# A change to a kernel

A Trainium2 kernel in Tile. Each change is traced through the code before it is run; then its result is given, and at the end why.

## The inputs

From the reference program:

~~~python
D_MODEL = 1024
BATCH = 1
SEQ = 256
DEPTH = 2
DEC_BATCH = 1
DEC_SEQ = 32
PAST_LEN = 512
CHUNK = 64
QBLK = 128
D_MIX = D_MODEL
A_WIDTH = D_MIX // 2
A_HEAD_DIM = 64
A_HEADS = A_WIDTH // (2 * A_HEAD_DIM)
A_VDIM = 2 * A_HEAD_DIM
ATTN_SCALE = A_HEAD_DIM ** -0.5
B_WIDTH = D_MIX // 4
POOL_WINDOWS = (2, 4, 8, 16)
N_POOL_GROUPS = len(POOL_WINDOWS)
POOL_GROUP = B_WIDTH // N_POOL_GROUPS
POOL_HIST = max(POOL_WINDOWS) - 1
C_WIDTH = D_MIX // 4
CONV_W = 3
D_FF = 2816
ROPE_THETA = 10000.0
EPS = 1e-6
NEG_INF = -1e30
D_IN = 3 * A_WIDTH + B_WIDTH + 3 * C_WIDTH
SPLITS = [A_WIDTH, 2 * A_WIDTH, 3 * A_WIDTH, 3 * A_WIDTH + B_WIDTH,
          3 * A_WIDTH + B_WIDTH + C_WIDTH, 3 * A_WIDTH + B_WIDTH + 2 * C_WIDTH]
kernel_name = 'hybrid_stream_diffattn_pool_conv_step'
F32 = jnp.float32
_drawn_inputs = setup_inputs
def setup_inputs(seed: int = 0) -> dict:
    key = jax.random.key(seed)
    ks = jax.random.split(key, 32)
    def nrm(k, shape, s):
        return jax.random.normal(k, shape, F32) * s
    def gain(k, shape):
        return 1.0 + 0.1 * jax.random.normal(k, shape, F32)
    return {
        'x_prompt': nrm(ks[0], (BATCH, SEQ, D_MODEL), 1.0),
        'x_sample': nrm(ks[1], (DEC_BATCH, DEC_SEQ, D_MODEL), 1.0),
        'cache_k': nrm(ks[2], (DEPTH, DEC_BATCH, PAST_LEN, A_HEADS, 2 * A_HEAD_DIM), 1.0),
        'cache_v': nrm(ks[3], (DEPTH, DEC_BATCH, PAST_LEN, A_HEADS, A_VDIM), 1.0),
        'state_pool': nrm(ks[4], (DEPTH, DEC_BATCH, POOL_HIST, B_WIDTH), 1.0),
        'state_conv': nrm(ks[5], (DEPTH, DEC_BATCH, CONV_W - 1, C_WIDTH), 1.0),
        'norm_ffn1': gain(ks[6], (DEPTH, D_MODEL)),
        'ffn1_gate': nrm(ks[7], (DEPTH, D_MODEL, D_FF), D_MODEL ** -0.5),
        'ffn1_up': nrm(ks[8], (DEPTH, D_MODEL, D_FF), D_MODEL ** -0.5),
        'ffn1_down': nrm(ks[9], (DEPTH, D_FF, D_MODEL), D_FF ** -0.5),
        'norm_mix': gain(ks[10], (DEPTH, D_MODEL)),
        'w_in': nrm(ks[11], (DEPTH, D_MODEL, D_IN), D_MODEL ** -0.5),
        'lambda_q1': nrm(ks[12], (DEPTH, A_HEAD_DIM), 0.1),
        'lambda_k1': nrm(ks[13], (DEPTH, A_HEAD_DIM), 0.1),
        'lambda_q2': nrm(ks[14], (DEPTH, A_HEAD_DIM), 0.1),
        'lambda_k2': nrm(ks[15], (DEPTH, A_HEAD_DIM), 0.1),
        'subln': gain(ks[16], (DEPTH, A_VDIM)),
        'pool_w': nrm(ks[17], (DEPTH, N_POOL_GROUPS, POOL_GROUP, POOL_GROUP), POOL_GROUP ** -0.5),
        'pool_scale': gain(ks[18], (DEPTH, B_WIDTH)),
        'conv_w': nrm(ks[19], (DEPTH, CONV_W, C_WIDTH), CONV_W ** -0.5),
        'w_out': nrm(ks[20], (DEPTH, D_MIX, D_MODEL), D_MIX ** -0.5),
        'norm_ffn2': gain(ks[21], (DEPTH, D_MODEL)),
        'ffn2_gate': nrm(ks[22], (DEPTH, D_MODEL, D_FF), D_MODEL ** -0.5),
        'ffn2_up': nrm(ks[23], (DEPTH, D_MODEL, D_FF), D_MODEL ** -0.5),
        'ffn2_down': nrm(ks[24], (DEPTH, D_FF, D_MODEL), D_FF ** -0.5),
        'final_norm': gain(ks[25], (D_MODEL,)),
    }
def setup_inputs(seed=0):
    import zlib
    import numpy as np
    out = dict(_drawn_inputs(seed))
    spreads = {}
    factors = {}
    for name, (base, spread) in spreads.items():
        noise = np.random.default_rng([zlib.crc32(name.encode()), seed]).standard_normal(out[name].shape)
        drawn = base * np.exp(spread * noise) if base else spread * noise
        out[name] = __import__('jax').numpy.asarray(drawn.astype(out[name].dtype))
    for name, factor in factors.items():
        out[name] = (out[name] * factor).astype(out[name].dtype)
    return out
~~~

## The kernel

This version passes the check below. Parts that the changes do not touch are left out, as marked.

~~~python
import math
from contextlib import ExitStack
import numpy as np
import concourse.bass as bass
import concourse.tile as tile
from concourse import mybir
from concourse.masks import make_identity
F32 = mybir.dt.float32
F32R = mybir.dt.float32r
I32 = mybir.dt.int32
AF = mybir.ActivationFunctionType
ALU = mybir.AluOpType
AX = mybir.AxisListType
ET = mybir.EngineType
PSUM = bass.MemoryType.PSUM
P = 128
D = 1024
KD = D // P
SEQ = 256
DEC = 32
T = SEQ + DEC
PAST = 512
DEPTH = 2
DFF = 2816
KF = DFF // P
H = 4
HD = 64
HIST = 15
EPS = 1e-6
NEG = -1e30
CH = 2048
WARM = 10
SPLIT = 4
WINDOWS = (2, 4, 8, 16)
IN_ORDER = [0, 4, 1, 5, 8, 9, 2, 6, 10, 11, 3, 7, 14, 15, 12, 18, 13, 19, 16, 17]
NG = 7 * KD
C_SUB = NG
C_PSC = C_SUB + DEPTH
C_CW = C_PSC + 2 * DEPTH
C_SP = C_CW + 6 * DEPTH
C_SC = C_SP + 2 * DEPTH * HIST
NPAR = C_SC + 2 * DEPTH * 2
K_COS = 0
K_SIN = T
K_COR = 2 * T
K_INVW = K_COR + 32
K_UP = K_INVW + 2
NCON = K_UP + 1
def tile_step(ctx, tc, xT, w_gu, w_dn, w_in, w_out, par, con, lamv, ck, cvp, pw,
              yT, kT_o, vT_o, pool_o, conv_o):
    nc = tc.nc
    V, S, G, PE = nc.vector, nc.scalar, nc.gpsimd, nc.tensor
    const = ctx.enter_context(tc.tile_pool(name="const", bufs=1))
    xp = ctx.enter_context(tc.tile_pool(name="xp", bufs=1))
    raws = ctx.enter_context(tc.tile_pool(name="raws", bufs=3))
    wsp = ctx.enter_context(tc.tile_pool(name="wsp", bufs=5))
    tmp = ctx.enter_context(tc.tile_pool(name="tmp", bufs=2))
    ps_a = ctx.enter_context(tc.tile_pool(name="ps_a", bufs=4, space=PSUM))
    ps_s = ctx.enter_context(tc.tile_pool(name="ps_s", bufs=1, space=PSUM))
    ps_t = ctx.enter_context(tc.tile_pool(name="ps_t", bufs=2, space=PSUM))
# ... lines 61 to 70 left out
    def load_to(n):
        while pos[0] <= min(n, len(chunks) - 1):
            t = raws.tile([P, CH], F32, tag="raw", name="raw")
            i = pos[0]
            if i == 1:
                for a in range(2):
                    nc.sync.dma_start(t[:, a * 1024:(a + 1) * 1024], chunks[i][:, a * 1024:(a + 1) * 1024])
            elif i > 1:
                nc.sync.dma_start(t, chunks[i])
            raw[i] = t
            pos[0] += 1
    def split_to(n, hook=None):
        while pos[1] <= min(n, len(chunks) - 1):
# ... lines 84 to 87 left out
            for a in range(2):
                wh = wsp.tile([P, 8, P], F32R, tag="wh", name="wh")
                wl = wsp.tile([P, 8, P], F32R, tag="wl", name="wl")
                st = 2 if i == 0 else 4 if i == 1 else 8
                for b in range(0, 8, st):
                    if hook is not None:
                        hook((8 * a + b) // st)
                    src, sl = r3[:, 8 * a + b:8 * a + b + st, :], slice(b, b + st)
                    S.activation(wh[:, sl, :], src, AF.Copy)
                    V.tensor_tensor(wl[:, sl, :], src, wh[:, sl, :].bitcast(F32), ALU.subtract)
                pieces.append((wh, wl))
            whl[i] = pieces
            pos[1] += 1
    cur = [0]
    def next_chunk():
        i = cur[0]
        cur[0] += 1
        load_to(i + 3)
        split_to(i + 1)
        return whl.pop(i)
    ones = const.tile([P, P], F32, tag="ones", name="ones")
    V.memset(ones, 1.0)
    act0 = const.tile([P, 1], F32, tag="act0", name="act0")
    S.activation(act0, ones[:, 0:1], AF.Exp)
    par_t = const.tile([P, NPAR], F32, tag="par", name="par")
    nc.gpsimd.dma_start(par_t, par)
    lam_in = const.tile([1, DEPTH * 4, HD], F32, tag="lam_in", name="lam_in")
    nc.gpsimd.dma_start(lam_in, lamv)
    load_to(0)
    xall = xp.tile([P, KD, T], F32, tag="x", name="xall")
    xs = [xall[:, k, :] for k in range(KD)]
    for a, b in ((0, 1), (1, 2), (2, 4), (4, 6), (6, 8)):
# ... lines 120 to 122 left out
    con_t = const.tile([P, NCON], F32, tag="con", name="con")
    nc.sync.dma_start(con_t, con)
    pw_t = const.tile([P, DEPTH * 2, P], F32, tag="pw", name="pw_t")
    nc.sync.dma_start(pw_t, pw)
    def warm_up(n):
        warm = ps_a.tile([P, 512], F32, tag="acc", name="warm")
        for _ in range(n):
            PE.matmul(warm[:, 0:P], ones, ones, start=True, stop=True)
    warm_up(WARM)
    ident = const.tile([P, P], F32, tag="ident", name="ident")
    make_identity(nc, ident)
    mhalf = const.tile([P, 3], F32, tag="mhalf", name="mhalf")
    G.memset(mhalf, -0.5)
    xh = [None] * KD
    xl = [None] * KD
    ssum = [None, None]
    pss = []
    def operands(k, g):
        gc = par_t[:, g * KD + k:g * KD + k + 1]
        xh[k] = xp.tile([P, T], F32R, tag=f"xh{k}", name=f"xh{k}")
        xl[k] = xp.tile([P, T], F32R, tag=f"xl{k}", name=f"xl{k}")
        S.activation(xh[k], xs[k], AF.Copy, scale=gc)
        V.scalar_tensor_tensor(xl[k], xs[k], gc, xh[k].bitcast(F32), ALU.mult, ALU.subtract)
    def square(k, apart=0):
        sq = tmp.tile([P, T], F32, tag=("ssum" if k == 0 else "sq"), name="sq")
        S.activation(sq, xs[k], AF.Square)
        if k == 0 or apart:
            ssum[apart] = sq
        else:
            V.tensor_tensor(ssum[0], ssum[0], sq, ALU.add)
    def square_pool(k):
        sq = tmp.tile([P, T], F32, tag=("ssum" if k == 0 else "sq"), name="sq")
        G.tensor_tensor(sq, xs[k], xs[k], ALU.mult)
        if k == 0:
            ssum[0] = sq
        else:
            G.tensor_tensor(ssum[0], ssum[0], sq, ALU.add)
    TB = ((0, 0, P), (P, 0, P), (T - P, SEQ - T + P, DEC))
    def stats_a():
        ps = ps_t.tile([P, 512], F32, tag="tp", name="ps_ss")
        for b, (t0, _, _) in enumerate(TB):
            PE.matmul(ps[:, b:b + 1], ssum[0][:, t0:t0 + P], ones[:, 0:1], start=True, stop=True)
        a = tmp.tile([P, 3], F32, tag="rs_a", name="rs_a")
        V.tensor_scalar(a, ps[:, 0:3], 1.0 / D, EPS, ALU.mult, ALU.add)
        return diag(a, False)
    def stats_last(part, pss):
        for b, (t0, _, _) in enumerate(TB):
            PE.matmul(pss[b][:, 0:1], ssum[part][:, t0:t0 + P], ones[:, 0:1], start=part == 0, stop=part == 1)
        if part == 0:
            return None
        a = tmp.tile([P, 3], F32, tag="rs_a", name="rs_a")
        for b in range(3):
            V.tensor_scalar(a[:, b:b + 1], pss[b][:, 0:1], 1.0 / D, EPS, ALU.mult, ALU.add)
        return diag(a, True)
    def diag(a, fast):
        r = tmp.tile([P, 3], F32, tag="rs_r", name="rs_r")
        G.tensor_tensor(r, a, mhalf, ALU.pow)
        dg = tmp.tile([P, T], F32, tag="rs_d", name="rs_d", bufs=1)
        for b, (_, o, n) in enumerate(TB):
            if fast and b == 1:
                S.activation(dg[:, b * P:b * P + n], ident[:, o:o + n], AF.Copy, scale=r[:, b:b + 1])
            else:
                V.tensor_scalar(dg[:, b * P:b * P + n], ident[:, o:o + n], r[:, b:b + 1], None, ALU.mult)
        return dg
    def stats_b(dg, sbuf=True):
        ps = ps_t.tile([P, 512], F32, tag="tp", name="ps_r")
        PE.matmul(ps[:, :T], ones, dg, start=True, stop=True)
        if not sbuf:
            return ps[:, :T], None
        R = tmp.tile([P, T], F32, tag="R", name="R")
        V.tensor_copy(R, ps[:, :T])
        return ps[:, :T], R
    def stats_wide():
        ps = ps_t.tile([P, 512], F32, tag="tp", name="ps_w")
        PE.matmul(ps[:, :T], ones, ssum[0], start=True, stop=True)
        a = tmp.tile([P, T], F32, tag="rs_d", name="rs_w", bufs=1)
        V.tensor_scalar(a, ps[:, :T], 1.0 / D, EPS, ALU.mult, ALU.add)
        sh = tmp.tile([P, T], I32, tag="rs_u", name="rs_u", bufs=1)
        V.tensor_scalar(sh, a.bitcast(I32), 1, None, ALU.logical_shift_right)
        y = tmp.tile([P, T], I32, tag="rs_y", name="rs_y", bufs=1)
        V.tensor_scalar(y, sh, -1.0, float(0x5f3759df), ALU.mult, ALU.add)
        w, u = y.bitcast(F32), sh.bitcast(F32)
        for it in range(3):
            V.scalar_tensor_tensor(u, w, 0.25 ** it, w, ALU.mult, ALU.mult)
            V.tensor_tensor(u, u, a, ALU.mult)
            V.scalar_tensor_tensor(w, u, 3.0, w, ALU.subtract, ALU.mult)
        R = tmp.tile([P, T], F32, tag="R", name="R")
        V.tensor_scalar(R, w, -0.125, None, ALU.mult)
        return R
    def mm3(acc, w, b, mh, ml, first, last):
        wh, wl = w[b // 8]
        b = b % 8
        PE.matmul(acc, wh[:, b, :], mh, start=first, stop=False)
        PE.matmul(acc, wl[:, b, :], mh, start=False, stop=False)
        PE.matmul(acc, wh[:, b, :], ml, start=False, stop=last)
    def acc_tile():
        return ps_a.tile([P, 512], F32, tag="acc", name="acc")
    nlam = const.tile([P, DEPTH], F32, tag="nlam", name="nlam")
    gsub = const.tile([P, DEPTH], F32, tag="gsub", name="gsub")
    def small_params():
        lp = const.tile([1, DEPTH * 2, HD], F32, tag="lam_p", name="lam_p")
        la = lam_in.rearrange("o (a b) d -> o a b d", b=2)
        V.tensor_tensor(lp, la[:, :, 0, :], la[:, :, 1, :], ALU.mult)
        ls = const.tile([1, DEPTH, 2], F32, tag="lam_s", name="lam_s")
        V.tensor_reduce(ls.rearrange("o a b -> o (a b)"), lp, AX.X, ALU.add)
        le = const.tile([1, DEPTH, 2], F32, tag="lam_e", name="lam_e")
        S.activation(le, ls, AF.Exp)
        ld = const.tile([1, DEPTH], F32, tag="lam_d", name="lam_d")
        V.tensor_tensor(ld, le[:, :, 1], le[:, :, 0], ALU.subtract)
        for l in range(DEPTH):
            li = 0.8 - 0.6 * math.exp(-0.3 * l)
            V.tensor_scalar(ld[:, l:l + 1], ld[:, l:l + 1], -li, None, ALU.add)
            V.tensor_scalar(gsub[:, l:l + 1], par_t[:, C_SUB + l:C_SUB + l + 1], 1.0 - li, None, ALU.mult)
        return ld
    def bcast_lambda(ld):
        ps = ps_t.tile([P, 512], F32, tag="tp", name="ps_l")
        PE.matmul(ps[:, 0:DEPTH], ones[0:1, :], ld, start=True, stop=True)
        V.tensor_copy(nlam, ps[:, 0:DEPTH])
    def ffn(g_next, first, last):
        with tc.tile_pool(name="hp", bufs=1) as hp:
            R = None
            hh = [hp.tile([P, T], F32R, tag=f"hh{j}", name=f"hh{j}") for j in range(KF)]
            hl = [hp.tile([P, T], F32R, tag=f"hl{j}", name=f"hl{j}") for j in range(KF)]
            def evac(j, a2):
                ag, au = a2
                t1 = tmp.tile([P, T], F32, tag="t1", name="t1")
                V.tensor_tensor(t1, ag[:, :T], R, ALU.mult)
                t2 = tmp.tile([P, T], F32, tag="t2", name="t2")
                V.tensor_tensor(t2, au[:, :T], R, ALU.mult)
                S.activation(t1, t1, AF.Silu)
                h = t2
                V.tensor_tensor(h, t1, t2, ALU.mult)
                S.activation(hh[j], h, AF.Copy)
                V.tensor_tensor(hl[j], h, hh[j].bitcast(F32), ALU.subtract)
            dg = None
            early = []
            js = 2
            for j in range(KF):
                w = next_chunk()
                if j == 2:
                    sc = ps_s.tile([P, 2, 512], F32, tag="sc", name="sc")
# ... lines 264 to 266 left out
                for k in range(KD):
# ... lines 268 to 273 left out
                    if first and (j, k) == (2, 2):
                        R = stats_b(dg)[1]
                    if not first and (j, k) == (0, 4):
                        R = stats_wide()
# ... lines 278 to 287 left out
            for m in range(KD):
                acc = acc_tile()
                for k in range(KF):
# ... lines 291 to 294 left out
                    if last and b == KD * KF - 8:
                        sc = ps_s.tile([P, 2, 512], F32, tag="sc", name="sc")
                        pss.extend([sc[:, 0, :], sc[:, 1, :], ps_t.tile([P, 512], F32, tag="tp", name="ps_l")])
# ... lines 298 to 304 left out
    def mixer(l, g_next):
        with tc.tile_pool(name="mp", bufs=1) as mp, tc.tile_pool(name="mt", bufs=2) as mt, \
                tc.manual_schedule(engines={ET.Activation, ET.DVE, ET.Pool}):
            kts = mp.tile([P, H, PAST + DEC], F32, tag="kts", name="kts")
            cvt = mp.tile([P, 4, H * P], F32, tag="cvt", name="cvt")
            vtk = mp.tile([P, 2, H * P], F32, tag="vtk", name="vtk")
            vsm = mp.tile([DEC, H * P], F32, tag="vsm", name="vsm")
            vcat = mp.tile([P, H, DEC], F32, tag="vcat", name="vcat")
            qT = [mp.tile([P, T], F32, tag=f"q{h}", name=f"q{h}") for h in range(H)]
            kT = [mp.tile([P, SEQ], F32, tag=f"k{h}", name=f"k{h}") for h in range(H)]
            mh = mp.tile([P, KD, T], F32R, tag="mh", name="mh")
            ml = mp.tile([P, KD, T], F32R, tag="ml", name="ml")
            cosR = mp.tile([P, T], F32, tag="cosR", name="cosR")
            sinR = mp.tile([P, T], F32, tag="sinR", name="sinR")
            es_t = mp.tile([P, 2, PAST + DEC], F32, tag="es", name="es_t")
            sms = mp.tile([P, 4], F32, tag="sms", name="sms")
            hcR = {}
            yc = {}
            R = [None]
# ... lines 324 to 330 left out
            LAG = 0.2
            MARGIN = 1.1
            def charge(eng, cost):
                t = max(busy[eng], stage[0]) + cost
                busy[eng] = t
                stage[1] = max(stage[1], t)
            def start(g):
                t = [clock[0] + LAG, None, g]
                tasks.append(t)
                advance(t, t[0])
                return t
            def advance(t, at):
                stage[0] = stage[1] = at
                need = next(t[2], None)
                if need is None:
                    tasks.remove(t)
                else:
                    t[0], t[1] = stage[1] + LAG + need[0], need
            def ready_at(t):
                _, res, _, dep = t[1]
                at = t[0]
                if dep is not None:
                    at = max(at, done.get(dep, never) + LAG)
                return max(at + MARGIN, min(free[res])) if res else at
            def issue(t, at):
                _, res, cost, _ = t[1]
                if res:
                    slots = free[res]
                    slots[slots.index(min(slots))] = never
                    clock[0] = max(clock[0], at) + cost
                    at = clock[0]
                advance(t, at)
            def release(res):
                slots = free[res]
                slots[slots.index(never)] = stage[1] + LAG
            def mark(key):
                done[key] = stage[1]
            def poll():
                while True:
                    todo = min(((ready_at(t), n) for n, t in enumerate(tasks)), default=(never, 0))
                    if todo[0] > clock[0]:
                        return
                    issue(tasks[todo[1]], todo[0])
            def finish_task(t):
                while t in tasks:
                    at = ready_at(t)
                    others = [(ready_at(o), n) for n, o in enumerate(tasks) if o is not t and not o[1][1]]
                    first = min(others, default=(never, 0))
                    if first[0] < at:
                        issue(tasks[first[1]], first[0])
                    else:
                        issue(t, at)
            def finish_tasks():
                while tasks:
                    at, n = min((ready_at(t), n) for n, t in enumerate(tasks))
                    assert at < never
                    issue(tasks[n], at)
            def finish_until(keys):
                while any(k not in done for k in keys):
                    at, n = min((ready_at(t), n) for n, t in enumerate(tasks))
                    assert at < never
                    issue(tasks[n], at)
                clock[0] = max([clock[0]] + [done[k] for k in keys])
            def wait(res=None, cost=0.0, dep=None):
                return (0.0, res, cost, dep)
            class Costed:
                def __init__(self, eng, name):
                    self.eng, self.name = eng, name
                def __getattr__(self, op):
                    f = getattr(self.eng, op)
                    def call(out, *a, **kw):
                        n = max(a[0].free_size() if a and hasattr(a[0], "free_size") else 0, out.free_size())
                        if self.name == "act":
                            src = a[0]
                            c = (0.05 if src.space == PSUM else 0.1) + n / 1200.0 + (0.1 if "accum_out" in kw else 0.0)
                            c += sum(0.05 for x in ("scale", "bias") if hasattr(kw.get(x), "free_size"))
                        elif self.name == "dve":
                            c = 0.07 + n / 960.0
                        elif op == "tensor_tensor":
                            c = 0.3 + 0.165 * n if n < 4 else 0.1 + n * 0.0023
                        else:
                            c = 0.15
                        charge(self.name, c)
                        return f(out, *a, **kw)
                    return call
            V, S, G = Costed(nc.vector, "dve"), Costed(nc.scalar, "act"), Costed(nc.gpsimd, "pool")
            def main(*a):
                mm3(*a)
                clock[0] += 0.369
                poll()
            splits = {}
            def split_task(i):
                r3 = raw.pop(i).rearrange("p (a b) -> p a b", b=P)
                whl[i] = []
                pos[1] = i + 1
                for a in range(2):
                    wh = wsp.tile([P, 8, P], F32R, tag="wh", name="wh")
                    wl = wsp.tile([P, 8, P], F32R, tag="wl", name="wl")
                    whl[i].append((wh, wl))
                    for b in range(0, 8, SPLIT):
                        src, sl = r3[:, 8 * a + b:8 * a + b + SPLIT, :], slice(b, b + SPLIT)
                        yield wait()
                        S.activation(wh[:, sl, :], src, AF.Copy)
                        yield wait()
                        V.tensor_tensor(wl[:, sl, :], src, wh[:, sl, :].bitcast(F32), ALU.subtract)
            def chunk():
                i = cur[0]
                cur[0] += 1
                load_to(i + 3)
                if i in splits:
                    finish_task(splits.pop(i))
                w = whl.pop(i)
                splits[i + 1] = start(split_task(i + 1))
                return w
            def stats():
                ps = ps_t.tile([P, 512], F32, tag="tp", name="ps_ss")
                for b, (t0, _, _) in enumerate(TB):
                    PE.matmul(ps[:, b:b + 1], ssum[0][:, t0:t0 + P], ones[:, 0:1], start=True, stop=True)
                a = tmp.tile([P, 3], F32, tag="rs_a", name="rs_a")
                V.tensor_scalar(a, ps[:, 0:3], 1.0 / D, EPS, ALU.mult, ALU.add)
                r = tmp.tile([P, 3], F32, tag="rs_r", name="rs_r")
                G.tensor_tensor(r, a, mhalf, ALU.pow)
                yield wait()
                dg = tmp.tile([P, T], F32, tag="rs_d", name="rs_d", bufs=1)
                for b, (_, o, n) in enumerate(TB):
                    V.tensor_scalar(dg[:, b * P:b * P + n], ident[:, o:o + n], r[:, b:b + 1], None, ALU.mult)
                yield wait()
                ps = ps_t.tile([P, 512], F32, tag="tp", name="ps_r")
                PE.matmul(ps[:, :T], ones, dg, start=True, stop=True)
                V.tensor_tensor(sinR, con_t[:, K_SIN:K_SIN + T], ps[:, :T], ALU.mult)
                V.tensor_tensor(cosR, con_t[:, K_COS:K_COS + T], ps[:, :T], ALU.mult)
                yield wait()
                R[0] = tmp.tile([P, T], F32, tag="R", name="R")
                S.activation(R[0], ps[:, :T], AF.Copy)
            def rope(acc, h, isk):
                zw = mt.tile([P, T], F32, tag="zw", name="zw")
                for a in range(4):
                    b = a ^ 1
                    S.activation(zw[32 * a:32 * a + 32, :], acc[32 * b:32 * b + 32, :T], AF.Copy)
                yield wait()
                z = mt.tile([P, T], F32, tag="z", name="z")
                V.tensor_tensor(z, acc[:, :T], cosR, ALU.mult)
                G.tensor_tensor(zw, zw, sinR, ALU.mult)
                yield wait()
                if isk:
                    V.tensor_tensor(kT[h], z[:, :SEQ], zw[:, :SEQ], ALU.add)
                    V.tensor_tensor(kts[:, h, PAST:], z[:, SEQ:], zw[:, SEQ:], ALU.add)
                    nc.sync.dma_start(kT_o[l, h, :, 0:SEQ], kT[h])
                    nc.sync.dma_start(kT_o[l, h, :, SEQ:T], kts[:, h, PAST:])
                    mark(("k", h))
                else:
                    V.tensor_tensor(qT[h], z, zw, ALU.add)
                    mark(("q", h))
            def val(acc, h):
                v = mt.tile([P, SEQ], F32, tag="vT", name="vT")
# ... lines 486 to 490 left out
                tp = ps_t.tile([P, 512], F32, tag="tp", name="tpv")
                for b in range(2):
                    PE.transpose(tp[:, b * P:(b + 1) * P], v[:, b * P:(b + 1) * P], ident)
                yield wait()
                S.activation(vtk[:, :, h * P:(h + 1) * P],
                             tp[:, 0:SEQ].rearrange("p (b e) -> p b e", b=2), AF.Copy)
                release("tp")
                mark(("v", h))
            def val_s():
                yield wait("tp", 0.22)
                tp = ps_t.tile([P, 512], F32, tag="tp", name="tpvs")
                PE.transpose(tp[:, 0:P], vcat.rearrange("p h t -> p (h t)"), ident)
                yield wait()
                for h in range(H):
                    S.activation(vsm[:, h * P:(h + 1) * P], tp[32 * h:32 * h + 32, 0:P], AF.Copy)
                release("tp")
                mark("vs")
            def attn_p(h):
                yield wait(dep=("q", h))
                yield wait("sc", 1.3, ("k", h))
                sc = ps_s.tile([P, 2, 512], F32, tag="sc", name="sc")
                for c in range(2):
                    r = slice(64 * c, 64 * c + 64)
                    PE.matmul(sc[:, c, 0:256], qT[h][r, 128:256], kT[h][r, 0:256], start=True, stop=True)
                    PE.matmul(sc[:, c, 256:384], qT[h][r, 0:128], kT[h][r, 0:128], start=True, stop=True)
                yield wait()
                for c in range(2):
                    V.memset(sc[0:64, c, 64:448].rearrange("p (a b) -> p a b", b=128)[:, 1:3, 0:64], NEG)
                nm = mt.tile([P, 4], F32, tag="nm", name="nm")
# ... lines 520 to 523 left out
                e = mt.tile([P, 2, 384], F32, tag="e", name="e")
                sm = mt.tile([P, 4], F32, tag="sm", name="sm")
# ... lines 526 to 532 left out
                fr = mt.tile([P, 2], F32, tag="fr", name="fr")
# ... lines 534 to 536 left out
                V.scalar_tensor_tensor(a[:, 256:384], e[:, 1, 256:384], fr[:, 0:1], e[:, 0, 256:384],
                                       ALU.mult, ALU.add)
                V.scalar_tensor_tensor(a[:, 0:256], e[:, 1, 0:256], fr[:, 1:2], e[:, 0, 0:256],
                                       ALU.mult, ALU.add)
                yield wait("tp", 0.65)
                tp = ps_t.tile([P, 512], F32, tag="tp", name="tpa")
                for b in range(3):
                    PE.transpose(tp[:, b * P:(b + 1) * P], a[:, b * P:(b + 1) * P], ident)
                yield wait()
                aT = mt.tile([P, 384], F32, tag="aT", name="aT")
                S.activation(aT, tp[:, 0:384], AF.Copy)
                release("tp")
                yield wait(dep=("v", h))
                yield wait("tp", 0.65)
                o = ps_t.tile([P, 512], F32, tag="tp", name="o")
                es = slice(h * P, (h + 1) * P)
                PE.matmul(o[:, 0:P], aT[:, 256:384], vtk[:, 0, es], start=True, stop=True)
                PE.matmul(o[:, P:2 * P], aT[:, 0:128], vtk[:, 0, es], start=True, stop=False)
                PE.matmul(o[:, P:2 * P], aT[:, 128:256], vtk[:, 1, es], start=False, stop=True)
                yield from finish(o, sm[:, 0:2], 2, lambda t: t[:, h, 0:SEQ], ("m", h))
            def finish(o, s1, n, dst, key):
                yield wait()
                on = mt.tile([P, 2, P], F32, tag="on", name="on")
                ssq = mt.tile([P, 2], F32, tag="ssq", name="ssq")
                for b in range(n):
                    S.activation(on[:, b, :], o[:, b * P:(b + 1) * P], AF.Square, accum_out=ssq[:, b:b + 1])
                t = mt.tile([P, 2], F32, tag="nf", name="nf")
                V.scalar_tensor_tensor(t[:, :n], s1, EPS, s1, ALU.mult, ALU.mult)
                yield wait()
                V.scalar_tensor_tensor(t[:, :n], ssq[:, :n], 1.0 / P, t[:, :n], ALU.mult, ALU.add)
                yield wait()
                f = mt.tile([P, 2], F32, tag="nf2", name="nf2")
                G.tensor_tensor(f[:, :n], t[:, :n], mhalf[:, :n], ALU.pow)
                yield wait()
                for b in range(n):
                    S.activation(on[:, b, :], o[:, b * P:(b + 1) * P], AF.Copy, scale=f[:, b:b + 1])
                release("tp")
                yield wait("tp", 0.22 * n)
                tp = ps_t.tile([P, 512], F32, tag="tp", name="tpo")
                for b in range(n):
                    PE.transpose(tp[:, b * P:(b + 1) * P], on[:, b, :], ident)
                yield wait()
                src = tp[:, 0:n * P]
                dh, dl = dst(mh), dst(ml)
                if len(dh.shape) == 3:
                    src = src.rearrange("p (h t) -> p h t", h=H)
                S.activation(dh, src, AF.Copy, scale=gsub[:, l:l + 1])
                yield wait()
                V.scalar_tensor_tensor(dl, src, gsub[:, l:l + 1], dh.bitcast(F32), ALU.mult, ALU.subtract)
                release("tp")
                mark(key)
            def attn_s():
                yield wait(dep=("q", 3))
                yield wait(dep=("k", 3))
                for c in range(2):
                    yield wait("sc", 1.0)
                    sc = ps_s.tile([P, 2, 512], F32, tag="sc", name="scs")
                    r = slice(64 * c, 64 * c + 64)
                    for b in range(2):
                        for h in range(H):
                            PE.matmul(sc[32 * h:32 * h + 32, b, 0:272], qT[h][r, SEQ:T],
                                      kts[r, h, b * 272:(b + 1) * 272], start=True, stop=True)
                    yield wait()
                    nm = mt.tile([P, 1], F32, tag="nms", name="nms")
                    V.tensor_reduce(nm, sc[:, :, 0:272], AX.XY, ALU.max)
                    V.tensor_scalar(nm, nm, -0.125, None, ALU.mult)
                    yield wait()
                    S.activation(es_t[:, c, :].rearrange("p (b k) -> p b k", b=2), sc[:, :, 0:272], AF.Exp,
                                 scale=0.125, bias=nm, accum_out=sms[:, c:c + 1])
                    release("sc")
                yield wait()
                fr = mt.tile([P, 1], F32, tag="frs", name="frs")
                V.reciprocal(fr, sms[:, 1:2])
                V.scalar_tensor_tensor(fr, fr, nlam[:, l:l + 1], sms[:, 0:1], ALU.mult, ALU.mult)
                a = es_t[:, 0, :]
                V.scalar_tensor_tensor(a, es_t[:, 1, :], fr, es_t[:, 0, :], ALU.mult, ALU.add)
                aT = mp.tile([P, 5, P], F32, tag="aTs", name="aTs")
                yield wait("tp", 0.87)
                tp = ps_t.tile([P, 512], F32, tag="tp", name="tps")
                for b in range(4):
                    PE.transpose(tp[:, b * P:(b + 1) * P], a[:, b * P:(b + 1) * P], ident)
                yield wait("tp", 0.22)
                tp2 = ps_t.tile([P, 512], F32, tag="tp", name="tps2")
                PE.transpose(tp2[:DEC, 0:P], a[:, PAST:], ident)
                S.activation(aT[:, 0:4, :], tp.rearrange("p (b q) -> p b q", b=4), AF.Copy)
                S.activation(aT[:DEC, 4, :], tp2[:DEC, 0:P], AF.Copy)
                release("tp")
                release("tp")
                yield wait(dep="vs")
                yield wait("tp", 1.5)
                o = ps_t.tile([P, 512], F32, tag="tp", name="os")
                for b in range(5):
                    for h in range(H):
                        kk = slice(0, P) if b < 4 else slice(0, DEC)
                        vv = cvt[:, b, h * P:(h + 1) * P] if b < 4 else vsm[:, h * P:(h + 1) * P]
                        PE.matmul(o[32 * h:32 * h + 32, 0:P], aT[kk, b, 32 * h:32 * h + 32], vv,
                                  start=b == 0, stop=b == 4)
                yield from finish(o, sms[:, 0:1], 1, lambda t: t[:, 0:H, SEQ:T], "ms")
            def pool(acc, g):
                L = HIST + SEQ + HIST + DEC
                e = mt.tile([P, L], F32, tag="ext", name="ext")
# ... lines 638 to 645 left out
                w = mt.tile([P, L], F32, tag="ws", name="ws")
                w2 = mt.tile([P, L], F32, tag="ws2", name="ws2")
                G.tensor_tensor(w[:, 1:], e[:, 1:], e[:, :L - 1], ALU.add)
                if g == 0:
                    yield wait()
                    lag = 2
                else:
                    G.tensor_tensor(w2[:, 3:], w[:, 3:], w[:, 1:L - 2], ALU.add)
                    G.tensor_tensor(w[:, 7:], w2[:, 7:], w2[:, 3:L - 4], ALU.add)
                    yield wait()
                    lag = 8
                V.scalar_tensor_tensor(w2[:, HIST:], w[:, HIST - lag:L - lag], con_t[:, K_UP:K_UP + 1],
                                       w[:, HIST:], ALU.mult, ALU.add)
                V.tensor_tensor(w2[:, HIST:HIST + 16], w2[:, HIST:HIST + 16],
                                con_t[:, K_COR + 16 * g:K_COR + 16 * g + 16], ALU.mult)
                d = mt.tile([P, T], F32, tag="pd", name="pd")
                iw = con_t[:, K_INVW + g:K_INVW + g + 1]
# ... lines 663 to 667 left out
                yp = ps_t.tile([P, 512], F32, tag="tp", name="yp")
# ... lines 669 to 677 left out
            def times_R(acc, tag):
                t = mt.tile([P, T], F32, tag=tag, name=tag, bufs=1)
                V.tensor_tensor(t, acc[:, :T], R[0], ALU.mult)
                return t
            def conv(acc, g):
                L = 2 + SEQ + 2 + DEC
                e = mt.tile([P, L], F32, tag="ext", name="cext")
# ... lines 685 to 693 left out
                y = mt.tile([P, L], F32, tag="ws", name="cy")
                cw = [par_t[:, C_CW + l * 6 + j * 2 + g:C_CW + l * 6 + j * 2 + g + 1] for j in range(3)]
                S.activation(y[:, 2:], e[:, 0:L - 2], AF.Copy, scale=cw[0])
                yield wait()
                V.scalar_tensor_tensor(y[:, 2:], e[:, 1:L - 1], cw[1], y[:, 2:], ALU.mult, ALU.add)
                V.scalar_tensor_tensor(y[:, 2:], e[:, 2:], cw[2], y[:, 2:], ALU.mult, ALU.add)
                yc[g] = y
                mark(("y", g))
            def gate(acc, g):
                b = times_R(acc, f"bgR{g}")
                yield wait(dep=("y", g))
                y = yc[g]
                m = mt.tile([P, T], F32, tag="pd", name="cm")
                V.tensor_tensor(m[:, :SEQ], b[:, :SEQ], y[:, 2:2 + SEQ], ALU.mult)
                V.tensor_tensor(m[:, SEQ:], b[:, SEQ:], y[:, 4 + SEQ:], ALU.mult)
                yield wait()
                S.activation(mh[:, 6 + g, :], m, AF.Copy)
                yield wait()
                V.tensor_tensor(ml[:, 6 + g, :], m, mh[:, 6 + g, :].bitcast(F32), ALU.subtract)
                mark(("m", 6 + g))
            def after(mi, acc):
# ... lines 715 to 732 left out
            def residual(m, acc):
                V.tensor_tensor(xs[m], acc[:, :T], xs[m], ALU.add)
                yield wait()
                gc = par_t[:, g_next * KD + m:g_next * KD + m + 1]
                xh[m] = xp.tile([P, T], F32R, tag=f"xh{m}", name=f"xh{m}")
                xl[m] = xp.tile([P, T], F32R, tag=f"xl{m}", name=f"xl{m}")
                S.activation(xh[m], xs[m], AF.Copy, scale=gc)
                sq = tmp.tile([P, T], F32, tag=("ssum" if m == 0 else "sq"), name="sq")
                S.activation(sq, xs[m], AF.Square)
                yield wait()
                V.scalar_tensor_tensor(xl[m], xs[m], gc, xh[m].bitcast(F32), ALU.mult, ALU.subtract)
                if m == 0:
                    ssum[0] = sq
                else:
                    V.tensor_tensor(ssum[0], ssum[0], sq, ALU.add)
            nc.scalar.activation(act0, xl[0][:, 0:1].bitcast(F32), AF.Exp, scale=0.0)
            busy["act"] = 1.3
            w = chunk()
            a2 = [acc_tile() for _ in range(2)]
            for q in range(2):
                for k in range(KD - 1):
                    main(a2[q][:, :T], w, q * KD + k, xh[k], xl[k], k == 0, False)
                    if q == 1 and k == 2:
                        st = start(stats())
            for q in range(2):
                k = KD - 1
                main(a2[q][:, :T], w, q * KD + k, xh[k], xl[k], False, True)
            finish_task(st)
            for q in range(2):
                after(IN_ORDER[q], a2[q])
            for i in range(2, 20, 2):
                w = chunk()
                if i == 4:
                    nc.sync.dma_start(kts[:, :, 0:PAST], ck[l])
                if i == 8:
                    nc.sync.dma_start(cvt, cvp[l])
                for q in range(2):
                    acc = acc_tile()
                    for k in range(KD):
                        main(acc[:, :T], w, q * KD + k, xh[k], xl[k], k == 0, k == KD - 1)
                    after(IN_ORDER[i + q], acc)
            order = [4, 5, 0, 1, 2, 3, 6, 7]
            acc4 = [acc_tile() for _ in range(4)]
            for n in range(4):
# ... lines 777 to 780 left out
                for q in range(4):
                    for a, k in enumerate(ks):
                        main(acc4[q][:, :T], w, (n % 2) * 8 + 2 * q + a, mh[:, k, :], ml[:, k, :],
                             k == order[0], k == order[-1])
                    if n == 3:
                        start(residual(q, acc4[q]))
            S.activation(act0, mh[:, 7, 0:1].bitcast(F32), AF.Silu, scale=0.0)
            for m in range(4, KD):
                if m % 2 == 0:
# ... lines 790 to 794 left out
            finish_tasks()
    yg = None
    ld = small_params()
    split_to(0, lambda k: operands(k, 0))
    for k in range(KD):
        square_pool(k)
    for l in range(DEPTH):
        ffn(3 * l + 1, l == 0, False)
        mixer(l, 3 * l + 2)
        if l + 1 == DEPTH:
            yp = ctx.enter_context(tc.tile_pool(name="yp", bufs=1))
            yg = yp.tile([P, KD, T], F32, tag="yg", name="yg")
        ffn(3 * l + 3, False, l + 1 == DEPTH)
    warm_up(4)
    dg = stats_last(1, pss)
    warm_up(6)
    R = stats_b(dg, False)[0]
# ... lines 812 to 815 left out
_OUTS = [
# ... lines 817 to 846 left out
    def gu(g, u):
        w = np.stack([g, u], axis=1).reshape(DEPTH, 2, KD, P, KF, P)
        return w.transpose(0, 4, 3, 2, 1, 5).reshape(DEPTH, KF, P, CH)
    def dn(w):
        w = w.reshape(DEPTH, KF, P, KD, P).transpose(0, 2, 3, 1, 4)
        return w.reshape(DEPTH, P, KF // 2, CH).transpose(0, 2, 1, 3)
# ... lines 853 to 883 left out
def kernel(**inputs):
# ... lines 885 to 888 left out
    for name, a in _pack(inputs).items():
        a = np.ascontiguousarray(a)
        arrays[f"in_{name}"] = a
        args.append(nc.dram_tensor(f"in_{name}", a.shape, mybir.dt.from_np(a.dtype), kind="ExternalInput").ap())
    for n, (shape, dt) in enumerate(_OUTS):
        args.append(nc.dram_tensor(f"out_{n}", shape, dt, kind="ExternalOutput").ap())
# ... lines 895 to 907 left out
~~~

## The check

Each version is built for the chip and then run in the instruction-level simulator with its race detector on. The run must end, and the outputs must be finite and agree with the reference within bounds. A version can fail by a data race, a semaphore race, a deadlock, NaN or inf, wrong values, a read of memory that it has not written, or a refusal by the build. The simulator fills memory that was never written with NaN and refuses most reads of bytes that still belong to an earlier tile. Tile gives a tile its slot at its first write; tiles of one tag take their slots in the order in which the code first writes them, while other ready work may be reordered; a deadlock over slots is found when the kernel is built.

## Change 1, to the kernel above

~~~diff
--- before.py
+++ after.py
@@ -107,6 +107,7 @@
         return whl.pop(i)
     ones = const.tile([P, P], F32, tag="ones", name="ones")
     V.memset(ones, 1.0)
+    ones_r = const.tile([P, P], F32R, tag="ones_r", name="ones_r")
     act0 = const.tile([P, 1], F32, tag="act0", name="act0")
     S.activation(act0, ones[:, 0:1], AF.Exp)
     par_t = const.tile([P, NPAR], F32, tag="par", name="par")
@@ -131,6 +132,7 @@
     warm_up(WARM)
     ident = const.tile([P, P], F32, tag="ident", name="ident")
     make_identity(nc, ident)
+    V.tensor_copy(ones_r, ones)
     mhalf = const.tile([P, 3], F32, tag="mhalf", name="mhalf")
     G.memset(mhalf, -0.5)
     xh = [None] * KD
@@ -192,9 +194,19 @@
         R = tmp.tile([P, T], F32, tag="R", name="R")
         V.tensor_copy(R, ps[:, :T])
         return ps[:, :T], R
-    def stats_wide():
+    def spread_split(S, V):
+        sh = tmp.tile([P, T], F32R, tag="rs_u", name="rs_h", bufs=1)
+        sl = tmp.tile([P, T], F32R, tag="rs_y", name="rs_l", bufs=1)
+        S.activation(sh, ssum[0], AF.Copy)
+        V.tensor_tensor(sl, ssum[0], sh.bitcast(F32), ALU.subtract)
+        return [sh, sl]
+    def spread_sum(parts):
         ps = ps_t.tile([P, 512], F32, tag="tp", name="ps_w")
-        PE.matmul(ps[:, :T], ones, ssum[0], start=True, stop=True)
+        for n in range(2):
+            PE.matmul(ps[:, :T], ones_r, parts[n], start=n == 0, stop=n == 1)
+        parts.clear()
+        return ps
+    def inverse_root(V, ps, R):
         a = tmp.tile([P, T], F32, tag="rs_d", name="rs_w", bufs=1)
         V.tensor_scalar(a, ps[:, :T], 1.0 / D, EPS, ALU.mult, ALU.add)
         sh = tmp.tile([P, T], I32, tag="rs_u", name="rs_u", bufs=1)
@@ -203,11 +215,16 @@
         V.tensor_scalar(y, sh, -1.0, float(0x5f3759df), ALU.mult, ALU.add)
         w, u = y.bitcast(F32), sh.bitcast(F32)
         for it in range(3):
+            yield
             V.scalar_tensor_tensor(u, w, 0.25 ** it, w, ALU.mult, ALU.mult)
             V.tensor_tensor(u, u, a, ALU.mult)
             V.scalar_tensor_tensor(w, u, 3.0, w, ALU.subtract, ALU.mult)
+        V.tensor_scalar(R, w, -0.125, None, ALU.mult)
+    def stats_wide():
+        ps = spread_sum(spread_split(S, V))
         R = tmp.tile([P, T], F32, tag="R", name="R")
-        V.tensor_scalar(R, w, -0.125, None, ALU.mult)
+        for _ in inverse_root(V, ps, R):
+            pass
         return R
     def mm3(acc, w, b, mh, ml, first, last):
         wh, wl = w[b // 8]
@@ -588,23 +605,35 @@
             def attn_s():
                 yield wait(dep=("q", 3))
                 yield wait(dep=("k", 3))
+                yield wait("sc")
+                yield wait("tp", 1.3)
+                tn = ps_t.tile([P, 512], F32, tag="tp", name="scn")
+                sc = ps_s.tile([P, 2, 512], F32, tag="sc", name="scs")
+                for dst, k0, n in ((tn[:, 0:2 * DEC].rearrange("p (c k) -> p c k", c=2), PAST, DEC), (sc, 0, PAST)):
+                    for h in range(H):
+                        for c in range(2):
+                            r = slice(64 * c, 64 * c + 64)
+                            PE.matmul(dst[32 * h:32 * h + 32, c, 0:n], qT[h][r, SEQ:T], kts[r, h, k0:k0 + n],
+                                      start=True, stop=True)
+                yield wait()
+                sn = mt.tile([P, 2, DEC], F32, tag="sn", name="sn", bufs=1)
+                S.activation(sn, tn[:, 0:2 * DEC].rearrange("p (c k) -> p c k", c=2), AF.Copy)
+                release("tp")
+                nm = mt.tile([P, 4], F32, tag="nms", name="nms")
+                V.tensor_reduce(nm[:, 0:2], sc, AX.X, ALU.max)
+                V.tensor_reduce(nm[:, 2:4], sn, AX.X, ALU.max)
+                V.tensor_tensor(nm[:, 0:2], nm[:, 0:2], nm[:, 2:4], ALU.max)
+                V.tensor_scalar(nm[:, 0:2], nm[:, 0:2], -0.125, None, ALU.mult)
+                yield wait()
                 for c in range(2):
-                    yield wait("sc", 1.0)
-                    sc = ps_s.tile([P, 2, 512], F32, tag="sc", name="scs")
-                    r = slice(64 * c, 64 * c + 64)
-                    for b in range(2):
-                        for h in range(H):
-                            PE.matmul(sc[32 * h:32 * h + 32, b, 0:272], qT[h][r, SEQ:T],
-                                      kts[r, h, b * 272:(b + 1) * 272], start=True, stop=True)
-                    yield wait()
-                    nm = mt.tile([P, 1], F32, tag="nms", name="nms")
-                    V.tensor_reduce(nm, sc[:, :, 0:272], AX.XY, ALU.max)
-                    V.tensor_scalar(nm, nm, -0.125, None, ALU.mult)
-                    yield wait()
-                    S.activation(es_t[:, c, :].rearrange("p (b k) -> p b k", b=2), sc[:, :, 0:272], AF.Exp,
-                                 scale=0.125, bias=nm, accum_out=sms[:, c:c + 1])
-                    release("sc")
-                yield wait()
+                    S.activation(es_t[:, c, 0:PAST], sc[:, c, :], AF.Exp, scale=0.125, bias=nm[:, c:c + 1],
+                                 accum_out=sms[:, c:c + 1])
+                release("sc")
+                for c in range(2):
+                    S.activation(es_t[:, c, PAST:], sn[:, c, :], AF.Exp, scale=0.125, bias=nm[:, c:c + 1],
+                                 accum_out=sms[:, 2 + c:3 + c])
+                yield wait()
+                V.tensor_tensor(sms[:, 0:2], sms[:, 0:2], sms[:, 2:4], ALU.add)
                 fr = mt.tile([P, 1], F32, tag="frs", name="frs")
                 V.reciprocal(fr, sms[:, 1:2])
                 V.scalar_tensor_tensor(fr, fr, nlam[:, l:l + 1], sms[:, 0:1], ALU.mult, ALU.mult)
~~~

### Trace

1. Hunks in the diff's order.
 - Hunk 1 adds `ones_r`, a [128,128] F32R tile in `const` (512 B per partition).
 - Hunk 2 fills it with `V.tensor_copy(ones_r, ones)` after `make_identity`.
 - Hunk 3 replaces the fp32 matmul in `stats_wide` by `spread_split` (tags `rs_u`, `rs_y`, F32R) and `spread_sum` (two F32R matmuls into one `tp` bank). It also moves the head of the root into `inverse_root`.
 - Hunk 4 turns the root into a generator with three yields, and `stats_wide` drains it.
 - Hunk 5 rewrites `attn_s`. One `sc` tile (two banks) takes 512 past keys for both halves c, one `tp` tile `tn` takes the 32 new keys for both halves, and `sn` (tag `sn`, bufs=1), `nm` [P,4] and `sms[:, 2:4]` are new or newly used.

2. Is `ones_r` written before its read? Its only reader is `PE.matmul(ps[:, :T], ones_r, parts[n], ...)` inside `stats_wide`, called from `ffn`. The writer `V.tensor_copy(ones_r, ones)` stands earlier, in the set-up code, and the value 1.0 is exact in any rounding. Both matmul operands are F32R, from SBUF, and the output is fp32 in PSUM with 288 columns, within one bank. That is legal.

3. Could `rs_u` or `rs_y` deadlock or be overwritten early? Trip by trip, `sh` (F32R) takes `rs_u` at the ACT write and `sl` takes `rs_y` at the DVE write. Matmuls n=0 (start) and n=1 (stop) read them. Then `a` in `rs_d` reads `ps`, so both matmuls are over. Next the I32 `sh` takes `rs_u` and `y` takes `rs_y`. The old tiles have no reader left, since `parts.clear()` drops them and `inverse_root` never names them. All four are 288*4 = 1152 B, so the slots fit. No cycle arises.

4. Does the split lose accuracy? `sh` holds the rounded sum and `sl` the residue, `ssum[0] - sh`, itself rounded. The sum sh+sl carries the value to far below the first rounding, and the products with 1.0 add in fp32. The generator is run to exhaustion by `for _ in inverse_root(V, ps, R): pass`, so the three iterations and `V.tensor_scalar(R, w, -0.125, ...)` are all emitted. The value of `R` is as before.

5. `attn_s` now holds `sc` while it asks for `tp`: `yield wait("sc")`, then `yield wait("tp", 1.3)`. Can the model reach `assert at < never`? A cycle could close through a task that holds `tp` while waiting for `sc`. The printed holders of `tp` are `val_s`, `finish`, the `tp` parts of `attn_p` and the tail of `attn_s`. Each releases without asking for `sc`; `finish` runs `release("tp")` before its next `wait("tp", ...)`. `attn_p` asks for `sc` holding nothing. The line that releases `sc` in `attn_p`, and parts of `val` and `pool`, are left out. On the printed lines no cycle closes.

6. Slot order in the real build: the first loop entry is `tn`, so its first matmul precedes that of `sc`. The readers of `tn` are one ACT copy into `sn`; those of `sc` are the DVE reduction and two ACT exponentials, all emitted before `release("sc")`. The old body reused the single `sc` buffer between c=0 and c=1, with a wait on the readers of c=0. That wait is gone because both halves now live together. What it protected is examined in step 8.

7. Shapes and values. `kts` has 544 columns; `kts[r, h, 512:544]` is [64,32] and `kts[r, h, 0:512]` is [64,512], exactly one bank. `qT[h][r, 256:288]` is [64,32]. `sn` is [128,2,32]. `V.tensor_reduce(nm[:, 0:2], sc, AX.X, ALU.max)` reduces [128,2,512] to two columns, one per half. The reduction of `sn` gives columns 2:4, and their maximum times -0.125 is the bias. The exponentials fill `es_t[:, c, 0:512]` and `es_t[:, c, 512:544]`. The accumulators cover `sms` columns 0 to 3, all written before `V.tensor_tensor(sms[:, 0:2], sms[:, 0:2], sms[:, 2:4], ALU.add)`, and `sms` is [P,4]. Nothing here is unwritten or wrong in value.

8. Which PE tiles write which banks? The inner loop is `for c in range(2)` with `r = slice(64 * c, 64 * c + 64)`. Both operands of c=0 start at partition 0 and those of c=1 start at partition 64: two disjoint row tiles of the array. The output starts at partition 32h.
 - For `sc`, `dst[32h:32h+32, c, 0:512]`: c=0 lands in the first bank and c=1 in the second. Different row tiles, different banks.
 - For `tn`, h=0: c=0 writes partitions 0..31, columns 0..31; c=1 writes partitions 0..31, columns 32..63. Both are in the one 2 KiB bank of `tn`, same quadrant.
 - Middle trip, h=2: partitions 64..95, the same two column ranges. Last trip, h=3: partitions 96..127, again the same bank and quadrant.
 Is anything ordering the pair c=0 then c=1? Both are independent matmuls on PE, issued back to back, with no reader between them, disjoint columns and no semaphore.

9. What order does the queue give? The Trainium skill's PSUM page states that different row tiles may not access one bank at the same time, that software must synchronise them, and that two TensorE writes from different row tiles of one tiling mode into one bank × quadrant raise `PSUM_COLLISION`. Its TensorE page shows matmuls in distinct row groups running concurrently, starts about 4 ns apart. In-order completion does not separate them, since a 32-column matmul streams far longer than that offset. Tile gives two TensorE instructions only queue order, which does not cover row tiles. Each of the four (c=0, c=1) pairs in `tn` therefore touches one bank × quadrant with nothing keeping them apart. The consecutive pairs (h, c=1) and (h+1, c=0) also share the bank in other quadrants.

10. Did the earlier text have the same access? The old `attn_s` used one c per `sc` tile, so both of its banks were written from one row tile and the other half came after the buffer was released. `attn_p` writes `sc[:, c, ...]` from rows 64c, one bank per row tile. In `os`, the K=128 and K=32 matmuls share row group 0, so they are not disjoint row tiles. The one-bank, two-row-tile access is new with `tn`.

11. Remaining places: PSUM stays at 4 + 2 + 2 = 8 banks. SBUF grows by 512 B for `ones_r` and 256 B for `sn`; the total cannot be formed and the growth is small. `has_written` does no harm, because every `tn` and `sc` matmul has start and stop and nothing accumulates.

12. Weighing: the F32R sum, the slots, the shapes and the softmax arithmetic close. The open fault is the pair of row tiles writing the single `tn` bank, present on every schedule in both layers at the first run of `attn_s`. It should surface as a PSUM bank conflict, before any wrong value. The remaining doubt is whether the race detector treats two queue-ordered PE writes in disjoint columns as a conflict. The forecast is a failure as a race.

Verdict before the run: it fails with a data race (chance of passing: 27 in 100).

### Result

The version failed with a data race.

~~~text
PsumBankConflict: PSUM bank conflict (core 0): PE WRITE(scn_3318) and the earlier PE WRITE(scn_3318) both use PSUM bank 7, partitions 0-31, and nothing orders them: the earlier instruction is PE instruction #2013 and engine PE is only synchronized with PE instructions through #1958. PSUM collision: two Tensor Engine matmuls from different row tiles (stationary operands at SBUF partitions 0 and 64, tiling mode 64x32) write the same PSUM bank quadrant (partitions 0-31 and 0-31) without ordering. The PE array runs different row tiles of one tiling mode concurrently; on trn2 this is NRT error 1004 (PSUM_COLLISION) at 4 or more fp32 columns per matmul and silently wrong sums at 1-2 columns.
Prior Instruction I-3320 :  PE Matmult out=[dt.float32@scn_3318_set:[[512, 32], [1, 32]]] in=[dt.float32@kts_2503_set+512:[[2176, 64], [1, 32]], dt.float32@q0_2508_set+256:[[288, 64], [1, 32]]] start_tensor_calc=True stop_tensor_calc=True tile_size=(64, 32) tile_position=(0, 0) 
Current Instruction I-3321 :  PE Matmult out=[dt.float32@scn_3318_set+32:[[512, 32], [1, 32]]] in=[dt.float32@kts_2503_set+139776:[[2176, 64], [1, 32]], dt.float32@q0_2508_set+18688:[[288, 64], [1, 32]]] start_tensor_calc=True stop_tensor_calc=True tile_size=(64, 32) tile_position=(64, 0) 
~~~

## Trying a fix

Step 8 found it: `scn_3318` takes the h=0 halves, I-3320 and I-3321, from row tiles 0 and 64 in bank 7, partitions 0-31. A repair needs, short of a wait or an explicit drain between the two row tiles' writes, one row tile per `tn`, with the other half's tile ordered behind its reader. No other printed place shares the slip.

~~~diff
--- before.py
+++ after.py
@@ -606,18 +606,23 @@
                 yield wait(dep=("q", 3))
                 yield wait(dep=("k", 3))
-                yield wait("sc")
-                yield wait("tp", 1.3)
-                tn = ps_t.tile([P, 512], F32, tag="tp", name="scn")
+                sn = mt.tile([P, 2, DEC], F32, tag="sn", name="sn", bufs=1)
+                for c in range(2):
+                    yield wait("tp", 0.2)
+                    tn = ps_t.tile([P, 512], F32, tag="tp", name="scn")
+                    r = slice(64 * c, 64 * c + 64)
+                    for h in range(H):
+                        PE.matmul(tn[32 * h:32 * h + 32, 0:DEC], qT[h][r, SEQ:T], kts[r, h, PAST:],
+                                  start=True, stop=True)
+                    yield wait()
+                    S.activation(sn[:, c, :], tn[:, 0:DEC], AF.Copy)
+                    release("tp")
+                yield wait("sc", 1.1)
                 sc = ps_s.tile([P, 2, 512], F32, tag="sc", name="scs")
-                for dst, k0, n in ((tn[:, 0:2 * DEC].rearrange("p (c k) -> p c k", c=2), PAST, DEC), (sc, 0, PAST)):
-                    for h in range(H):
-                        for c in range(2):
-                            r = slice(64 * c, 64 * c + 64)
-                            PE.matmul(dst[32 * h:32 * h + 32, c, 0:n], qT[h][r, SEQ:T], kts[r, h, k0:k0 + n],
-                                      start=True, stop=True)
-                yield wait()
-                sn = mt.tile([P, 2, DEC], F32, tag="sn", name="sn", bufs=1)
-                S.activation(sn, tn[:, 0:2 * DEC].rearrange("p (c k) -> p c k", c=2), AF.Copy)
-                release("tp")
+                for h in range(H):
+                    for c in range(2):
+                        r = slice(64 * c, 64 * c + 64)
+                        PE.matmul(sc[32 * h:32 * h + 32, c, :], qT[h][r, SEQ:T], kts[r, h, 0:PAST],
+                                  start=True, stop=True)
+                yield wait()
                 nm = mt.tile([P, 4], F32, tag="nms", name="nms")
                 V.tensor_reduce(nm[:, 0:2], sc, AX.X, ALU.max)
~~~

Each `tn` is now written from one row tile, and a bank reused by the next `tn` waits for the ACT copy. The two halves of `sc` stay in separate banks. Nothing is held while `sc` or `tp` is asked for, so no slot cycle appears. The changed task timing may reorder other work around left-out lines, and the F32R sum has not yet been checked against the reference. Both risks look moderate to small. Chance of passing: 85 in 100.

The patched version passed the check.

The run confirms the patched version, F32R sum and softmax included, within the check's bounds; it was not run on a chip. It cures the fault, giving up the shared `tn` tile and the single ACT copy for both halves.

"A repair needs ... the other half's tile ordered behind its reader" is false: a separate bank is enough, and `ps_t` has `bufs=2`. "Nothing is held" is true of the new head but not of all of `attn_s`: the tail holds `tps` while asking for `tps2`.

## Why change 1 failed

The deciding rule is in the message and in the Trainium skill's PSUM page: different row tiles of one tiling mode may not write one bank × quadrant unordered, disjoint columns included. In `attn_s` before the change, each `sc` tile served a single c, and the next one waited for the single slot's readers. A chip would be harmed: that page measured error 1004 at 4 or more fp32 columns per matmul, and here there are 32 (this kernel on a chip: not run).

The trace in hindsight. The forecast of the failure was right, and steps 8 and 9 decided it. Step 5 is false in its list, "The printed holders of `tp` are `val_s`, `finish`, the `tp` parts of `attn_p` and the tail of `attn_s`": `val` also prints `release("tp")`, and the new head of `attn_s` holds `tn`. The absence of a cycle there rested partly on left-out lines of `attn_p`, `val` and `pool`; the build reached the simulator, so no slot deadlock was found. The result also settles step 12's doubt: disjoint columns and queue order do not excuse the pair. The passing run of the patched version bears out steps 4 and 7 on values, within the check's bounds.

To carry over. When a change packs matmul outputs whose operands start at different SBUF partitions (here 0 and 64) into one PSUM tile, check, for row tiles of one tiling mode, that each row tile has its own bank per quadrant, or that a wait or an explicit drain orders one row tile's writes behind the other's, because neither disjoint columns nor queue order separates them.
